# A change to a kernel

A Trainium2 kernel in raw Bass. Each change is traced through the code before it is run; then its result is given, and at the end why.

## The inputs

From the reference program:

~~~python
D_MODEL = 1024
BATCH = 1
SEQ = 256
DEPTH = 2
GLA_HEADS = 4
GLA_DK = 64
GLA_DV = 128
GLA_KEY = GLA_HEADS * GLA_DK
GLA_VAL = GLA_HEADS * GLA_DV
GATE_RANK = 16
GATE_NORMALIZER = 16.0
CHUNK = 64
CONV_CH = 512
CONV_WIDTH = 31
MIX_WIDTH = GLA_VAL + CONV_CH
IN_COLS = 2 * GLA_KEY + 2 * GLA_VAL + GATE_RANK + 2 * CONV_CH
D_FF = 2816
N_EXPERTS = 8
TOP_K = 2
N_DENSE = (DEPTH + 1) // 2
N_MOE = DEPTH // 2
EPS = 1e-6
kernel_name = "hybrid_gla_conformer_moe_trunk"
_drawn_inputs = setup_inputs
def setup_inputs(seed: int = 0) -> dict:
    key = jax.random.key(seed)
    ks = jax.random.split(key, 24)
    f32 = jnp.float32
    nrm = lambda k, s, sc: jax.random.normal(k, s, f32) * sc
    D = D_MODEL
    return {
        "x": jax.random.normal(ks[0], (BATCH, SEQ, D), f32),
        "ln1_w": 1.0 + nrm(ks[1], (DEPTH, D), 0.02),
        "w_in": nrm(ks[2], (DEPTH, D, IN_COLS), D ** -0.5),
        "w_gate_up": nrm(ks[3], (DEPTH, GATE_RANK, GLA_KEY), GATE_RANK ** -0.5),
        "b_gate": nrm(ks[4], (DEPTH, GLA_KEY), 0.1),
        "gla_norm_w": 1.0 + nrm(ks[5], (DEPTH, GLA_DV), 0.02),
        "conv_w": nrm(ks[6], (DEPTH, CONV_WIDTH, CONV_CH), CONV_WIDTH ** -0.5),
        "conv_b": nrm(ks[7], (DEPTH, CONV_CH), 0.02),
        "cn_w": 1.0 + nrm(ks[8], (DEPTH, CONV_CH), 0.02),
        "cn_b": nrm(ks[9], (DEPTH, CONV_CH), 0.02),
        "w_out": nrm(ks[10], (DEPTH, MIX_WIDTH, D), MIX_WIDTH ** -0.5),
        "ln2_w": 1.0 + nrm(ks[11], (DEPTH, D), 0.02),
        "wd_gate": nrm(ks[12], (N_DENSE, D, D_FF), D ** -0.5),
        "wd_up": nrm(ks[13], (N_DENSE, D, D_FF), D ** -0.5),
        "wd_down": nrm(ks[14], (N_DENSE, D_FF, D), D_FF ** -0.5),
        "w_router": nrm(ks[15], (N_MOE, D, N_EXPERTS), D ** -0.5),
        "we_gate": nrm(ks[16], (N_MOE, N_EXPERTS, D, D_FF), D ** -0.5),
        "we_up": nrm(ks[17], (N_MOE, N_EXPERTS, D, D_FF), D ** -0.5),
        "we_down": nrm(ks[18], (N_MOE, N_EXPERTS, D_FF, D), D_FF ** -0.5),
        "final_norm_w": 1.0 + nrm(ks[19], (D,), 0.02),
    }
def setup_inputs(seed=0):
    import zlib
    import numpy as np
    out = dict(_drawn_inputs(seed))
    spreads = {}
    factors = {}
    for name, (base, spread) in spreads.items():
        noise = np.random.default_rng([zlib.crc32(name.encode()), seed]).standard_normal(out[name].shape)
        drawn = base * np.exp(spread * noise) if base else spread * noise
        out[name] = __import__('jax').numpy.asarray(drawn.astype(out[name].dtype))
    for name, factor in factors.items():
        out[name] = (out[name] * factor).astype(out[name].dtype)
    return out
~~~

## The kernel

This version passes the check below. Parts that the changes do not touch are left out, as marked.

~~~python
from contextlib import ExitStack
import concourse.bass as bass
from concourse import mybir
F32 = mybir.dt.float32
F32R = mybir.dt.float32r
I32 = mybir.dt.int32
U8 = mybir.dt.uint8
ALU = mybir.AluOpType
ACT = mybir.ActivationFunctionType
AX = mybir.AxisListType.X
P = 128
UNIT = 2048
# ... lines 13 to 17 left out
def trunk(nc, x, ln1_w, w_in, w_gate_up, b_gate, gla_norm_w, conv_w, conv_b, cn_w, cn_b, w_out,
          ln2_w, wd_gate, wd_up, wd_down, w_router, we_gate, we_up, we_down, final_norm_w, out):
    _, T, D = x.shape
    L, _, IN_COLS = w_in.shape
    RANK, KEY = w_gate_up.shape[1:]
    DV = gla_norm_w.shape[1]
    TAPS, CH = conv_w.shape[1:]
    VAL = w_out.shape[1] - CH
    HEADS = VAL // DV
    DK = KEY // HEADS
    FF = wd_gate.shape[2]
    NE = w_router.shape[2]
    TT, KD, CT, KT = T // P, D // P, CH // P, KEY // P
    HALF = D // 2
# ... lines 32 to 47 left out
    def number_of(l, name):
        return BASE[l] + ORDER[l].index(name)
# ... lines 50 to 70 left out
    LATER_BY = [3] * (EC - 2) + [2, 2]
    PICK, SEL_AT = TURN[1], 7
# ... lines 73 to 79 stand in the diff
            return ctx.enter_context(nc.semaphore(name))
        def on(stack):
            return lambda name, shape, dt=F32: stack.enter_context(nc.sbuf_tensor(name, shape, dt))
        sb = on(ctx)
# ... lines 84 to 88 left out
        X = sb("X", [P, TT, D])
        s_t = ExitStack()
        t_mem = on(s_t)("t_mem", [P, 2, KD * T])
        s_t.close()
        t_hi = sb("t_hi", [P, KD, T], F32R)
        t_lo = sb("t_lo", [P, KD, T], F32R)
        lnw = sb("lnw", [P, D])
# ... lines 96 to 103 stand in the diff
        s_gr.close()
        gr_both = sb("gr_both", [P, L, KD, 2, RANK], F32R)
        gr_hi, gr_lo = gr_both[:, :, :, 0, :], gr_both[:, :, :, 1, :]
        wgu = sb("wgu", [2 * RANK, L, KEY])
        rt = sb("rt", [P, KD, NE])
# ... lines 109 to 113 left out
        dest_of = sb("dest_of", [P, NE, TT])
        dest_at = sb("dest_at", [P, 2], I32)
        meta = sb("meta", [P, 1 + EXTRA + 1], I32)
        number = sb("number", [P, EXTRA, NE])
        idle = sb("idle", [P, 40])
# ... lines 119 to 129 stand in the diff
        h = on(s1)("h", [P, TT, D])
        s1.close()
        s2 = ExitStack()
        sm = on(s2)
        qk = sm("qk", [P, 2, KT, T])
        o_sq = qk[:].rearrange("p a k t -> p (a k t)")
        qkE = [sm("qkE", [P, 2, KT, T])[:], lnw[:].rearrange("p (a k t) -> p a k t", a=2, k=KT)]
        og = qkE[0].rearrange("p a k t -> p (a k t)")
        Difs = sm("Difs", [P, 2, KT, T])
        cum = sm("cum", [P, KT, T])
        att = sm("att", [P, 2, 2 * TT, P])
# ... lines 141 to 155 stand in the diff
        sd = on(s3)
        dg = sd("dg", [P, 512])
# ... lines 158 to 182 left out
        before = se("before", [P, P])
# ... lines 184 to 187 left out
        YB = ctx.enter_context(nc.psum_tensor("YB", [P, 4, 512], F32))
        WBS = ctx.enter_context(nc.psum_tensor("WBS", [P, 4, 512], F32))
        WB = [WBS[:, i, :] for i in range(4)]
# ... lines 191 to 195 left out
        rows_ready, lnw_ready = sem("rows_ready"), sem("lnw_ready")
# ... lines 197 to 199 left out
        pool_step, consts_ready, turned_rows, params_ready = sem("pool_step"), sem("consts_ready"), sem("turned_rows"), sem("params_ready")
# ... lines 201 to 204 left out
        first_half_raw = sem("first_half_raw")
        added = sem("added")
# ... lines 207 to 216 stand in the diff
            "dif_ready", "decay_ready", "qkE_ready", "level_done", "level_read"))
        coarse_read = sem("coarse_read")
# ... lines 219 to 246 left out
        LEVELS = [P, 64, 32, 16, 8, 4, 2, 1, 0]
        COARSE, FINE = 3, 6
# ... lines 249 to 258 stand in the diff
        def in_bank(name):
            return YB[:, 2 + "QK".index(name), :] if name in "QK" else WB[IN_BANK[name]]
        def turn_bank(j, q):
            return WB[TURN_BANKS[j][q]]
        def o_banks(k):
            return WBS[:, k:k + 2, :].rearrange("p a c -> p (a c)")
        def slot_use(n):
# ... lines 266 to 277 stand in the diff
        wu_v = we_up[0].rearrange("e (k p) f -> e p k f", p=P)
        wd_v = we_down[0].rearrange("e (k p) n -> e p k n", p=P)
# ... lines 280 to 286 stand in the diff
            for t in range(TT):
                sp.dma_start(X[:, t, :], x[0, P * t:P * (t + 1), :]).then_inc(x_ready[t], 16)
            def load(n, src, k):
                slot, _ = slot_use(n)
                if n >= RAW:
                    sp.wait_ge(unit_used, used(n - RAW))
                if n == 0:
                    dst = raw[0][:].rearrange("p (k c) -> p k c", k=k)
                    sp.dma_start(dst[:, 0:k // 2], src[:, 0:k // 2]).then_inc(first_half_raw, 16)
                    sp.dma_start(dst[:, k // 2:], src[:, k // 2:]).then_inc(raw_ready[0], 16)
                    return
                sp.dma_start(raw[slot][:].rearrange("p (k c) -> p k c", k=k), src).then_inc(raw_ready[slot], 16)
            def load_mixer(l):
                for j, name in enumerate(ORDER[l]):
                    c0 = IN_AT[name]
                    load(BASE[l] + j, w_in[l, :, c0:c0 + 256].rearrange("(k p) c -> p k c", p=P), 8)
                    if l == 0 and j == 0:
                        for layer in range(L):
                            sp.dma_start(gr_raw[:, layer], w_in[layer, :, OFF_R:OFF_R + RANK].rearrange("(k p) c -> p k c", p=P)).then_inc(gr_ready, 16)
                    if l == 0 and j == 1:
                        for layer in range(L):
                            small(layer)
                        sp.dma_start(pv_rows[L * NPV:L * NPV + KD, :], ln2_w[1].rearrange("(k p) -> k p", p=P)).then_inc(rows_ready, 16)
                        for part in range(2):
                            sp.dma_start(wgu[RANK * part:RANK * (part + 1)], w_gate_up.rearrange("l r c -> r l c")).then_inc(small_ready, 16)
                        sp.dma_start(rt_raw[:], w_router[0].rearrange("(k p) e -> p k e", p=P)).then_inc(small_ready, 16)
# ... lines 313 to 325 left out
            def load_expert(e, item):
                for u, (what, c, part) in enumerate(plan):
# ... lines 328 to 332 left out
                    else:
                        w = wg_v if what == "gate" else wu_v
                        if u in LAST_UNITS:
                            ks = slice(4 * LAST_UNITS.index(u), 4 * LAST_UNITS.index(u) + 4)
                            both = raw[slot][:].rearrange("p (k c) -> p k c", k=4)
# ... lines 338 to 341 left out
                    sp.dma_start(raw[slot][:].rearrange("p (k c) -> p k c", k=k), src).then_inc(raw_ready[slot], 16)
            sp.wait_ge(unit_used, used(MOE0 - RAW))
            for e in range(NE):
                load_expert(e, e)
            sp.wait_ge(meta_ready, 1)
# ... lines 347 to 351 left out
            for t in range(TT):
                sp.wait_ge(normed, 4 * TT + [1, 3][t])
                sp.dma_start(out[0, P * t:P * (t + 1), :], h[:, t, :]).then_inc(out_stored, 16)
            sp.wait_ge(out_stored, 16 * TT)
        norm_weights = [ln1_w[0], ln2_w[0], ln1_w[1], ln2_w[1], final_norm_w]
        @block.gpsimd
        def _(pool):
            steps = [0]
            def step(ins):
                steps[0] += 1
                ins.then_inc(pool_step, 1)
                pool.wait_ge(pool_step, steps[0])
            step(pool.memset(ident[:], 0.0))
            step(pool.affine_select(out=ident[:], in_=ident[:], compare_op=ALU.not_equal, fill=1.0, base=0,
# ... lines 366 to 371 stand in the diff
                    m = mask_f[:, n, :].rearrange("p (b s) -> p b s", s=2 * s)[:, :, s:2 * s]
                    nb = P // (2 * s)
# ... lines 374 to 385 left out
                pool.memset(number[:, k, :], float(k + 1)).then_inc(consts_ready, 1)
            for l in range(L):
# ... lines 388 to 393 stand in the diff
                    pool.memset(lnw[:], 0.0).then_inc(pads_ready, 1)
                pool.wait_ge(h_turned, 8 * l + 4)
                pool.memset(qkE[0], 0.0).then_inc(pads_ready, 1)
                if l:
# ... lines 398 to 403 stand in the diff
                    pool.wait_ge(added, 3 * TT)
                    pool.affine_select(out=before[:], in_=ones[:], compare_op=ALU.is_ge, fill=0.0, base=0,
# ... lines 406 to 427 left out
            def load_rows(t):
                for rank in range(2):
                    r0 = 1 + T * rank + P * t
# ... lines 431 to 446 left out
        def _(act):
# ... lines 448 to 479 left out
            def after_unit(n):
                act.wait_ge(unit_used, used(n))
            def mixer(l):
                b = BASE[l]
                def decays(n):
                    Dif = Difs[:, n % 2]
                    act.wait_ge(dif_ready, 8 * l + n + 1)
                    if n == 0:
                        act.activation(Dif[:, :, 0:P], Dif[:, :, 0:P], ACT.Exp, scale=1.0 / 16.0)
                        act.activation(Dif[:, :, P:T], cum[:, :, P:T], ACT.Exp, scale=1.0 / 16.0).then_inc(decay_ready, 1)
                    else:
                        act.activation(Dif, Dif, ACT.Exp, scale=1.0 / 16.0).then_inc(decay_ready, 1)
                def v_half(g):
                    after_unit(number_of(l, f"V{g}"))
                    act.activation(v[:, :, 256 * g:256 * (g + 1)], in_bank(f"V{g}").rearrange("p (t c) -> p t c", t=TT),
                                   ACT.Copy).then_inc(v_ready, 1)
                def coarse(n):
# ... lines 497 to 500 left out
                    for r in range(2):
                        bank = YB[:, 2 * (n % 2) + r, :]
                        if n == 0:
                            act.activation(attx[:, r].rearrange("p a i -> p (a i)"), bank[:, 0:2 * P], ACT.Copy).then_inc(coarse_read, 1)
                            continue
                        for p0 in range(0, P, 2 * s):
                            act.activation(att[p0:p0 + s, r, :, p0 + s:p0 + 2 * s],
                                           bank.rearrange("p (a i) -> p a i", i=P)[p0:p0 + s, :, p0 // 2:p0 // 2 + s],
                                           ACT.Copy).then_inc(coarse_read, 1)
                def conv_gate(g):
                    after_unit(number_of(l, f"CB{g}"))
                    if g or l:
                        act.wait_ge(cu_ready, 2 * l + g)
                    if g == 0 and l:
# ... lines 515 to 533 stand in the diff
                preload(ACT.Exp)
                if l == 0:
                    act.wait_ge(params_ready, 1)
                act.wait_ge(logit_done, l + 1)
                for k in range(KT):
                    act.activation(Difs[:, 0, k, :], YB[:, 1, T * k:T * (k + 1)], ACT.Abs,
                                   bias=pv[:, l, PV_BG + k:PV_BG + k + 1]).then_inc(gate_abs, 1)
                act.wait_ge(gate_abs, KT * (l + 1))
                act.activation(Difs[:, 0], Difs[:, 0], ACT.Exp, scale=-1.0).then_inc(gate_exp, 1)
                act.wait_ge(gate_exp, l + 1)
                act.activation(Difs[:, 0], Difs[:, 0], ACT.Ln, bias=1.0).then_inc(gate_ln, 1)
# ... lines 545 to 559 left out
                act.activation(qk[:, 1].rearrange("p k t -> p (k t)"), in_bank("Q"), ACT.Copy, scale=DK ** -0.5).then_inc(qk_ready, 1)
                after_unit(number_of(l, "K"))
                act.activation(qk[:, 0].rearrange("p k t -> p (k t)"), in_bank("K"), ACT.Copy).then_inc(qk_ready, 1)
                act.wait_ge(pads_ready, 3 * (l + 1) + 1)
# ... lines 564 to 570 stand in the diff
                decays(3)
# ... lines 572 to 579 left out
                decays(5)
# ... lines 581 to 589 stand in the diff
                    after_unit(number_of(l, f"G{g}"))
                    act.activation(og[:, 512 * g:512 * (g + 1)], in_bank(f"G{g}"), ACT.Silu).then_inc(og_ready, 1)
                preload(ACT.Sqrt)
                act.wait_ge(o_done, l + 1)
                for t in range(TT):
                    act.activation(o_sq[:, 512 * t:512 * (t + 1)], WB[t], ACT.Square).then_inc(o_squared, 1)
                act.wait_ge(o_summed, TT * (l + 1))
                act.activation(o_ss[:], o_ss[:], ACT.Sqrt, scale=1.0 / DV, bias=eps[:]).then_inc(o_rooted, 1)
                act.wait_ge(o_turned, l + 1)
# ... lines 599 to 610 stand in the diff
                    act.wait_ge(c_centred, TT * l + t + 1)
                    act.activation(by_tile[t], acc[:, :, P * t:P * (t + 1)], ACT.Square).then_inc(c_squared, 1)
                for t in range(TT):
                    tok = slice(P * t, P * (t + 1))
                    act.wait_ge(c_varied, TT * l + t + 1)
                    act.activation(c_rms[:, tok], WB[SQUARE_BANK[t]][:, 0:P], ACT.Sqrt, scale=1.0 / CH, bias=eps[:]).then_inc(c_rooted, 1)
                preload(ACT.Silu)
                for t in range(TT):
                    act.wait_ge(c_scaled, TT * l + t + 1)
                    for c in range(CT):
                        act.activation(by_tile[t][:, c, :], acc[:, c, P * t:P * (t + 1)], ACT.Silu,
                                       scale=pv[:, l, PV_CW + c:PV_CW + c + 1], bias=pv[:, l, PV_CBB + c:PV_CBB + c + 1]).then_inc(c_silu, 1)
                    act.wait_ge(c_silu, CT * (TT * l + t + 1))
                    act.activation(t_hi[:, HEADS:HEADS + CT, P * t:P * (t + 1)], by_tile[t], ACT.Copy).then_inc(c_hi, 1)
                hi(b + N_MIX + 1)
            act.dma_start(lnw[0:KD, 0:P], ln1_w[0].rearrange("(k p) -> k p", p=P)).then_inc(first_lnw_ready, 16)
# ... lines 627 to 633 left out
            act.activation(w_hi[:, hi_slot(0), 0:UNIT // 2], raw[0][:, 0:UNIT // 2], ACT.Copy).then_inc(first_half_hi, 1)
# ... lines 635 to 662 left out
            done = 3
# ... lines 664 to 694 left out
            def expert(i, prev, stored=True):
                preload(ACT.Silu)
                for u in range(N_FF):
                    if u >= 2:
                        hi(MOE0 + u, i)
                    if u == 2 and prev is not None:
                        act.wait_ge(unit_used, i * N_FF + MOE0)
                        if stored:
                            if prev >= 2:
                                act.wait_ge(y_stored, 16 * (prev - 1))
                            act.activation(h[:, prev % 2, :], YB[:, 0:2, :].rearrange("p a c -> p (a c)"), ACT.Copy,
                                           scale=slot_gate[:]).then_inc(y_hi_ready, 1)
# ... lines 707 to 750 left out
        def _(dve):
# ... lines 752 to 765 left out
            def normalize(j, t):
# ... lines 767 to 775 left out
                dve.scalar_tensor_tensor(out=h[:, t, :], in0=X[:, t, :], scalar=rstd[:, t:t + 1], in1=weights,
                                         op0=ALU.mult, op1=ALU.mult).then_inc(normed, 1)
# ... lines 778 to 784 left out
            def residual(t):
                dve.tensor_tensor(X[:, t, :], X[:, t, :], YB[:, 2 * t:2 * t + 2, :].rearrange("p a c -> p (a c)"),
                                  ALU.add).then_inc(added, 1)
            def seam(j, n, behind_first=None):
# ... lines 789 to 794 left out
                after_unit(n)
                residual(1)
                normalize(j, 1)
# ... lines 798 to 828 stand in the diff
                        if w == 0:
                            dve.wait_ge(cu_ready, 2 * l + c // 2 + 1)
                            dve.tensor_scalar(acc[:, c, :], cu[:, c, 0:T], taps[:, l, 0, c:c + 1],
                                              pv[:, l, PV_CB + c:PV_CB + c + 1], ALU.mult, ALU.add).then_inc(conv_step[c], 1)
                        else:
                            dve.wait_ge(conv_step[c], TAPS * l + w)
                            dve.scalar_tensor_tensor(out=acc[:, c, :], in0=cu[:, c, w:w + T], scalar=taps[:, l, w, c:c + 1],
                                                     in1=acc[:, c, :], op0=ALU.mult, op1=ALU.add).then_inc(conv_step[c], 1)
                    done[0] += count
# ... lines 838 to 856 left out
                def decayed(n):
# ... lines 858 to 863 left out
                    dve.tensor_tensor(halves(qkE[n % 2], KT * T, s), halves(qk[:], KT * T, s), halves(Difs[:, n % 2], 0, s),
                                      ALU.mult).then_inc(qkE_ready, 1)
# ... lines 866 to 877 left out
                    dve.copy_predicated(dst, mask, src).then_inc(level_read, 1)
# ... lines 879 to 892 stand in the diff
                dve.tensor_copy(gr_t, YB[0:2 * RANK, 0, 0:T]).then_inc(gr_copied, 1)
# ... lines 894 to 913 left out
                differences(0)
# ... lines 915 to 921 stand in the diff
                    lo(b + 5)
                    conv(12)
# ... lines 924 to 926 left out
                differences(2)
# ... lines 928 to 933 stand in the diff
                lo(b + 9)
                conv(4)
# ... lines 936 to 949 left out
                level_read_out(5)
# ... lines 951 to 961 stand in the diff
                    dve.wait_ge(o_squared, TT * l + t + 1)
                    dve.tensor_reduce(o_ss[:, HEADS * t:HEADS * (t + 1)], o_sq[:, 512 * t:512 * (t + 1)].rearrange("p (a c) -> p a c", c=DV),
                                      AX, ALU.add).then_inc(o_summed, 1)
# ... lines 965 to 976 left out
                for g in range(2):
                    dve.wait_ge(mix_hi, 2 * l + g + 1)
                    dve.scalar_tensor_tensor(out=t_lo[:, 2 * g:2 * g + 2, :].rearrange("p h t -> p (h t)"),
                                             in0=WB[g], scalar=pv[:, l, PV_GN:PV_GN + 1],
# ... lines 981 to 997 stand in the diff
                    tok = slice(P * t, P * (t + 1))
                    dve.wait_ge(c_summed, TT * l + t + 1)
                    dve.scalar_tensor_tensor(out=acc[:, :, tok], in0=WB[SUM_BANK[t]][:, 0:P].unsqueeze(1).broadcast_to([P, CT, P]),
                                             scalar=-1.0 / CH, in1=acc[:, :, tok], op0=ALU.mult, op1=ALU.add).then_inc(c_centred, 1)
                lo_half(b + 12, 1)
                for t in range(TT):
# ... lines 1004 to 1007 left out
                    dve.tensor_tensor(acc[:, :, tok], acc[:, :, tok], c_rms[:, tok].unsqueeze(1).broadcast_to([P, CT, P]),
                                      ALU.mult).then_inc(c_scaled, 1)
                lo_half(b + 13, 0)
                for t in range(TT):
                    tok = slice(P * t, P * (t + 1))
                    dve.wait_ge(c_hi, TT * l + t + 1)
                    dve.tensor_tensor(t_lo[:, HEADS:HEADS + CT, tok], c_sq.rearrange("p (c t) -> p c t", c=CT)[:, :, tok],
                                      t_hi[:, HEADS:HEADS + CT, tok].bitcast(F32), ALU.subtract).then_inc(c_lo, 1)
# ... lines 1016 to 1021 left out
            dve.tensor_copy(lnw[:, P:P + KD], YB[:, 1, 0:KD]).then_inc(first_lnw_columns, 1)
            normalize(0, 0)
            normalize(0, 1)
            for half, made, ready in ((0, first_half_hi, first_half_lo), (1, hi_ready, lo_ready)):
                if half:
                    turned(0, 0)
                part = slice(UNIT // 2 * half, UNIT // 2 * (half + 1))
# ... lines 1029 to 1031 left out
            dve.wait_ge(small_hi, L)
# ... lines 1033 to 1039 left out
            def dense_act(c, n):
# ... lines 1041 to 1044 left out
                dve.tensor_tensor(dact[:], dg[:], WB[2 + c % 2][:], ALU.mult).then_inc(dact_ready, 1)
# ... lines 1046 to 1051 left out
            done = 3
            for c in range(CHUNKS):
                while done < gate_at[c] + RING - d0:
                    lo(d0 + done)
                    done += 1
# ... lines 1057 to 1062 stand in the diff
                lo(d0 + done)
                done += 1
# ... lines 1065 to 1074 left out
            for half in range(2):
# ... lines 1076 to 1080 left out
                part = X[:, 1, HALF * half:HALF * (half + 1)]
                dve.tensor_tensor(part, part, YB[:, 2 + half, :], ALU.add).then_inc([half_added, added][half], 1)
# ... lines 1083 to 1085 left out
            def step(ins):
                steps[0] += 1
                ins.then_inc(route_step, 1)
                dve.wait_ge(route_step, steps[0])
            chosen, score, first, prefer, sorted_lg, sorted_score, second, comb, place, over, rank = (rout[:, k] for k in range(1, 12))
# ... lines 1091 to 1305 left out
        def _(pe):
# ... lines 1307 to 1426 left out
            def logits(t, g):
# ... lines 1428 to 1430 left out
                for k in range(4 * g, 4 * g + 4):
                    cols = NE * (KD - k)
                    at0 = (KD * NE) * t
# ... lines 1434 to 1448 left out
            def mixer(l):
# ... lines 1450 to 1455 left out
                def channels(name, **more):
                    channels_unit(number_of(l, name), in_bank(name), **more)
                def tokens(name):
                    tokens_unit(number_of(l, name), in_bank(name))
                def tokens_tile(name, t, j=None, within=None):
# ... lines 1461 to 1484 stand in the diff
                        src = qkE[n % 2]
                    else:
                        src = qk
                    if 2 <= n < COARSE + 2:
                        pe.wait_ge(coarse_read, COARSE_READS[-1] * l + COARSE_READS[n - 2])
                    elif n >= 2:
                        pe.wait_ge(level_read, FINE * l + n - 1 - COARSE)
                    if n == 0:
                        pairs = [(hp, hp, slice(0, P), slice(P, T)) for hp in range(2)]
                    else:
                        pairs = [(2 * t + hp, hp, slice(P * t, P * (t + 1)), slice(P * t, P * (t + 1))) for t in range(TT) for hp in range(2)]
                    for place, hp, js, is_ in pairs:
                        for r in range(2):
                            rows = slice(DK * r, DK * (r + 1))
                            bank = YB[:, 2 * (n % 2) + r, :]
                            queries, width = src[rows, 1, hp, is_], P
                            if 1 <= n < 8:
                                queries, width = queries.rearrange("p (b w) -> p b w", w=2 * LEVELS[n])[:, :, LEVELS[n]:], P // 2
                            ins = pe.matmul(bank[:, P * place:P * place + width], src[rows, 0, hp, js], queries, start=True, stop=True)
                    ins.then_inc(level_done, 1)
# ... lines 1505 to 1527 left out
                narrow(YB[0:2 * RANK, 0, 0:T], gr_both[:, l], 2 * l).then_inc(gr_done, 1)
# ... lines 1529 to 1533 left out
                if l == 0:
                    pe.wait_ge(params_ready, 1)
# ... lines 1536 to 1545 left out
                pe.wait_ge(cu_ready, 2 * l + 1)
# ... lines 1547 to 1550 left out
                level(2)
                level(3)
                pe.wait_ge(cu_ready, 2 * (l + 1))
# ... lines 1554 to 1568 stand in the diff
                for hd in range(HEADS):
                    hp, r = divmod(hd, 2)
                    vs = slice(DV * hd, DV * (hd + 1))
                    pe.matmul(WB[0][:, vs], att[:, r, hp, :], v[:, 0, vs], start=True, stop=True)
# ... lines 1573 to 1579 stand in the diff
                        a = HEADS * t + hd
                        c0 = T * (hd % 2) + P * t
                        ins = pe.transpose(WB[hd // 2][:, c0:c0 + P], o_sq[:, DV * a:DV * (a + 1)], ident[:])
# ... lines 1583 to 1586 left out
                def channel_sums(g):
                    pe.wait_ge(acc_summed, 2 * l + g + 1)
# ... lines 1589 to 1593 left out
                for t in range(TT):
                    pe.wait_ge(c_squared, TT * l + t + 1)
                    for c in range(CT):
                        ins = pe.matmul(WB[SQUARE_BANK[t]][:, 0:P], ones[:], c_sq[:, T * c + P * t:T * c + P * (t + 1)],
                                        start=(c == 0), stop=(c == CT - 1))
                    ins.then_inc(c_varied, 1)
                down_unit(b + N_IN + 1, t_hi, t_lo, 2, False)
# ... lines 1601 to 1611 stand in the diff
            tokens_half(n, WB[0], 0, 1)
            tokens_half(n + 1, WB[2], 0, within=lambda: turn_h(1, 1))
            tokens_half(n, WB[0], 1, 1)
            tokens_half(n + 1, WB[2], 1)
# ... lines 1616 to 1682 left out
            def expert(i, prev, stored=True):
                for u, (what, c, part) in enumerate(plan):
# ... lines 1685 to 1697 left out
                    else:
# ... lines 1699 to 1710 left out
                        for k in range(2 if u < N_FF - 1 else 0):
                            f = 2 * part + k
                            first, last = c == 0 and f == 0, False
# ... lines 1714 to 1752 left out
            for half in range(2):
                pe.wait_ge(end_hi, half + 1)
                pe.wait_ge(end_lo, half + 1)
                for t in range(TT):
                    scatter(2 * t + half, WB[2 * t + half])
_INS = ['x', 'ln1_w', 'w_in', 'w_gate_up', 'b_gate', 'gla_norm_w', 'conv_w', 'conv_b', 'cn_w', 'cn_b', 'w_out',
        'ln2_w', 'wd_gate', 'wd_up', 'wd_down', 'w_router', 'we_gate', 'we_up', 'we_down', 'final_norm_w']
def kernel(**inputs):
# ... lines 1761 to 1767 stand in the diff
        arrays[f"in_{name}"] = a
        args.append(nc.dram_tensor(f"in_{name}", a.shape, mybir.dt.from_np(a.dtype), kind="ExternalInput").ap())
    out = nc.dram_tensor("out", inputs["x"].shape, F32, kind="ExternalOutput").ap()
# ... lines 1771 to 1773 left out
~~~

## The check

Each version is built for the chip and then run in the instruction-level simulator with its race detector on. The run must end, and the outputs must be finite and agree with the reference within bounds. A version can fail by a data race, a semaphore race, a deadlock, NaN or inf, wrong values, a read of memory that it has not written, or a refusal by the build. The simulator fills memory that was never written with NaN and refuses most reads of bytes that still belong to an earlier tile. The race detector takes semaphore waits and drains, with what follows from them, as order. Queue order serves between TensorE's matmuls and transposes, except in the row-tile case below; on another engine it does not order a compute instruction's write after an earlier compute instruction's read, whatever the distance. It also counts as data races, when nothing orders them, two engines on one PSUM bank and 32-partition quadrant, reads included; two matmuls from different row tiles of one tiling mode into one bank and quadrant; and two Pool instructions in which different Q7 cores both read or both write the same 16 partitions, the cores being counted from each operand's start partition. A wait on an engine's compute instruction covers its earlier compute instructions. Most reads of SBUF or PSUM bytes last written under another tensor's name are refused, padding included.

## Change 1, to the kernel above

~~~diff
--- before.py
+++ after.py
@@ -73,7 +73,8 @@
     LAST_UP = UP_END[EC - 1]
     EXTRA = (2 * T) // (P + 1)
     ITEMS = NE + EXTRA
-    DIAGS = 6
+    APART = 16
+    QS = APART // 4
     ctx = ExitStack()
     with ctx:
         def sem(name):
@@ -96,8 +97,10 @@
         ident = sb("ident", [P, P])
         ones = sb("ones", [P, P])
         masks = sb("masks", [P, 8, P], U8)
-        taps = sb("taps", [P, L, TAPS, CT])
+        taps = sb("taps", [P, L, TAPS, 2])
+        taps_x = sb("taps_x", [P, L, QS, 2 * 8])
         NPV = KT + 3 * CT + 1
+        ident4 = sb("ident4", [P, 32])
         pv = sb("pv", [P, L, NPV])
         s_gr = ExitStack()
         gr_mem = on(s_gr)("gr_mem", [P, L, 2 * KD * RANK])
@@ -119,11 +122,12 @@
         s0 = ExitStack()
         sc = on(s0)
         sc("beside_h", [P, TT, D])
-        tap_rows = sc("tap_rows", [P, L, P])
+        tap_rows = sc("tap_rows", [P, P])
         pv_rows = sc("pv_rows", [P, P])
         gr_raw = sc("gr_raw", [P, L, KD, RANK])
         rt_raw = sc("rt_raw", [P, KD, NE])
-        sc("beside_cu", [P, 2880])
+        shift_rows = sc("shift_rows", [P, P])
+        sc("beside_cu", [P, 2880 - P])
         mask_f = sc("mask_f", [P, 8, P])
         s0.close()
         s1 = ExitStack()
@@ -141,15 +145,16 @@
         attx = sm("attx", [P, 2, 2, P])
         v = sm("v", [P, TT, VAL])
         PAD = TAPS - 1
-        cu = sm("cu", [P, CT, PAD + T])
-        c_sq = cu[:].rearrange("p c t -> p (c t)")[:, 0:CT * T]
+        cu = sm("cu", [P, 2, PAD + T])
         acc = sm("acc", [P, CT, T])
+        shifted = sm("shifted", [P, 8, T + APART - 4])
+        shift_w = sm("shift_w", [P, QS, 8, 2, 32])
+        c_sq = shifted[:].rearrange("p c t -> p (c t)")[:, 0:CT * T]
         c_rms = cum[:, 0, :]
         gr_t = Difs[0:2 * RANK, 1, 0, :]
         cgate = acc[:, 2:4, :]
-        diag = sm("diag", [P, DIAGS, P])
         o_ss = sm("o_ss", [P, TT * HEADS])
-        acc_sum = diag[:, 0:4, :].rearrange("p (g a) j -> p g (a j)", g=2)
+        acc_sum = shifted[:].rearrange("p c t -> p (c t)")[:, CT * T:(CT + 2) * T].rearrange("p (g t) -> p g t", g=2)
         xT = [Difs[:].rearrange("p a k t -> p (a k t)"), att[:].rearrange("p r a i -> p (r a i)")]
         s2.close()
         s3 = ExitStack()
@@ -207,10 +212,11 @@
         half_done, half_added, x_turned, xT_ready = sem("half_done"), sem("half_added"), sem("x_turned"), sem("xT_ready")
         gr_done, gr_copied, logit_done = (sem(s) for s in ("gr_done", "gr_copied", "logit_done"))
         cgate_ready, cu_ready, pads_ready = (sem(s) for s in ("cgate_ready", "cu_ready", "pads_ready"))
-        diag_ready, diag_used = sem("diag_ready"), sem("diag_used")
+        shift_rows_ready, shift_pads, shifted_ready, conv_grouped = (sem(s) for s in (
+            "shift_rows_ready", "shift_pads", "shifted_ready", "conv_grouped"))
         conv_step = [sem(f"conv_step{c}") for c in range(2)]
-        pairs_ready, batch_ready, conv_done, conv_placed, conv_added, acc_summed = (sem(s) for s in (
-            "pairs_ready", "batch_ready", "conv_done", "conv_placed", "conv_added", "acc_summed"))
+        ident4_ready, shift_w_ready, conv_placed, conv_added, acc_summed = (sem(s) for s in (
+            "ident4_ready", "shift_w_ready", "conv_placed", "conv_added", "acc_summed"))
         gate_abs, gate_exp, gate_ln, gate_min, gate_sub, cum_ready = (sem(s) for s in ("gate_abs", "gate_exp", "gate_ln", "gate_min", "gate_sub", "cum_ready"))
         qk_ready, v_ready = sem("qk_ready"), sem("v_ready")
         dif_ready, decay_ready, qkE_ready, level_done, level_read = (sem(s) for s in (
@@ -249,10 +255,7 @@
         COARSE_READS = [2, 4, 8]
         PV_BG, PV_CB, PV_CW, PV_CBB, PV_GN = 0, KT, KT + CT, KT + 2 * CT, KT + 3 * CT
         DVE_CONV = [(c, w) for w in range(TAPS) for c in (0, 1)]
-        APART = 16
-        PAIRS = TAPS - (APART - 1)
-        PE_CONV = [(c, w) for c in (3, 2) for w in range(APART - 1, TAPS)]
-        BY_SCALAR, BATCH = PAIRS, PAIRS // 2
+        PE_CONV = [(g, h, q) for g in (1, 0) for h in range(2) for q in range(QS)]
         IN_BANK = {"V0": 0, "V1": 3, "CA0": 1, "CB0": 2, "CA1": 1, "CB1": 2, "G0": 0, "G1": 1}
         SUM_BANK, SQUARE_BANK = [0, 1], [2, 3]
         TURN_BANKS = [[0, 1, 2, 3], [0, 1, 1, 3], [0, 1, 1, 2], [0, 1, 2, 3]]
@@ -266,12 +269,6 @@
             return n % RAW, n // RAW + 1
         def ring(item):
             return RING if item is None or isinstance(item, int) else MOE_RING
-        def tap_pairs(l):
-            return gr_mem[:, l, 0:4 * PAIRS].rearrange("p (b w c) -> p b w c", b=2, c=2)
-        def ident64(l):
-            return gr_mem[:, l, KD * RANK:KD * RANK + 64]
-        def pair_batch(n):
-            return t_mem[:, n, HEADS * T:(HEADS + CT) * T].rearrange("p (w b j) -> p w b j", b=2, j=64)
         def hi_slot(n, item=None):
             return (n - MOE0 + (N_FF * item if isinstance(item, int) else 0)) % ring(item)
         wg_v = we_gate[0].rearrange("e (k p) f -> e p k f", p=P)
@@ -280,7 +277,7 @@
         @block.sync
         def _(sp):
             def small(l):
-                sp.dma_start(tap_rows[0:TAPS * CT, l, :], conv_w[l].rearrange("w (c p) -> (w c) p", p=P)).then_inc(rows_ready, 16)
+                sp.dma_start(tap_rows[2 * TAPS * l:2 * TAPS * (l + 1), :], conv_w[l, :, 0:2 * P].rearrange("w (c p) -> w c p", p=P)).then_inc(rows_ready, 16)
                 for src, at0, k in ((b_gate, PV_BG, KT), (conv_b, PV_CB, CT), (cn_w, PV_CW, CT), (cn_b, PV_CBB, CT), (gla_norm_w, PV_GN, 1)):
                     r = l * NPV + at0
                     sp.dma_start(pv_rows[r:r + k, :], src[l].rearrange("(c p) -> c p", p=P)).then_inc(rows_ready, 16)
@@ -366,6 +363,15 @@
                                     pattern=[[-1, P]], channel_multiplier=1))
             step(pool.memset(eps[:], EPS))
             step(pool.memset(ones[:], 1.0))
+            step(pool.memset(shift_rows[:], 0.0))
+            for l in range(L):
+                for q in range(QS):
+                    for v_ in range(2):
+                        w0 = APART - 1 + 4 * q - APART * v_
+                        s0_ = max(0, -w0)
+                        r0 = 64 * l + 16 * q + v_
+                        pool.dma_start(shift_rows[r0:r0 + 15:2, 32 * s0_:P].rearrange("p (s c) -> p s c", c=32),
+                                       conv_w[l, w0 + s0_:w0 + 4, 2 * P:CH].rearrange("s (b c) -> b s c", c=32)).then_inc(shift_rows_ready, 16)
             step(pool.memset(mask_f[:], 0.0))
             for n, s in enumerate(LEVELS[1:]):
                 if s:
@@ -388,6 +394,7 @@
                 if l:
                     pool.wait_ge(added, 2 * TT)
                 pool.memset(cu[:, :, 0:PAD], 0.0).then_inc(pads_ready, 1)
+                pool.memset(shifted[:, :, 0:APART - 1], 0.0).then_inc(shift_pads, 1)
                 pool.memset(att[:], 0.0).then_inc(pads_ready, 1)
                 if l == 0:
                     pool.wait_ge(first_lnw_spread, 1)
@@ -398,6 +405,13 @@
                     pool.wait_ge(pads_ready, 3 + 3 * l)
                     for k in range(2 * TT):
                         pool.dma_start(y_rows[1 + P * k:1 + P * (k + 1), :], att[:].rearrange("p r a i -> p (r a i)")).then_inc(zeros_stored, 16)
+                pool.wait_ge(shift_pads, l + 1)
+                pool.wait_ge(cu_ready, 2 * (l + 1))
+                for g in (1, 0):
+                    for b in range(4):
+                        for s_ in range(4):
+                            pool.dma_start(shifted[32 * s_:32 * (s_ + 1), 4 * g + b, APART - 1 - s_:],
+                                           acc[32 * b:32 * (b + 1), 2 + g, 0:T - 3 + s_]).then_inc(shifted_ready, 16)
                 pool.wait_ge(level_done, 9 * (l + 1))
                 pool.dma_start(lnw[:], norm_weights[2 * l + 1].partition_broadcast(P)).then_inc(lnw_ready, 16)
                 if l:
@@ -515,19 +529,6 @@
                         act.wait_ge(c_silu, CT * l)
                     act.activation(cgate, in_bank(f"CB{g}").rearrange("p (c t) -> p c t", c=2),
                                    ACT.Sigmoid).then_inc(cgate_ready, 1)
-                made = [0]
-                def diagonals(count):
-                    for c, w in PE_CONV[made[0]:min(made[0] + count, BY_SCALAR)]:
-                        m = BY_SCALAR * l + made[0]
-                        if m >= DIAGS:
-                            act.wait_ge(diag_used, m - DIAGS + 1)
-                        if made[0] == 0:
-                            act.wait_ge(pairs_ready, l + 1)
-                        for b in range(2):
-                            ins = act.activation(diag[:, made[0] % DIAGS, 64 * b:64 * (b + 1)], ident64(l), ACT.Copy,
-                                                 scale=tap_pairs(l)[:, b, w - (APART - 1), c - 2:c - 1])
-                        ins.then_inc(diag_ready, 1)
-                        made[0] += 1
                 if l:
                     hi(b + 4)
                     hi(b + 5)
@@ -564,7 +565,6 @@
                 v_half(0)
                 hi(b + 8)
                 decays(2)
-                diagonals(DIAGS)
                 v_half(1)
                 hi(b + 9)
                 coarse(0)
@@ -581,9 +581,7 @@
                 hi(b + 12)
                 decays(6)
                 hi(b + 13)
-                diagonals(3)
                 decays(7)
-                diagonals(7)
                 preload(ACT.Silu)
                 act.wait_ge(level_done, 9 * l + 7)
                 for g in range(2):
@@ -599,12 +597,13 @@
                 for g in range(2):
                     act.activation(t_hi[:, 2 * g:2 * g + 2, :].rearrange("p h t -> p (h t)"), WB[g], ACT.Copy,
                                    scale=pv[:, l, PV_GN:PV_GN + 1]).then_inc(mix_hi, 1)
-                act.wait_ge(conv_done, l + 1)
-                for r in range(2):
-                    rows = slice(64 * r, 64 * (r + 1))
-                    for c in (2, 3):
-                        act.activation(acc[rows, c, :], WB[2 + r][rows, T * (c - 2):T * (c - 1)], ACT.Identity,
-                                       bias=pv[rows, l, PV_CB + c:PV_CB + c + 1]).then_inc(conv_placed, 1)
+                for i, g in enumerate((1, 0)):
+                    act.wait_ge(conv_grouped, 2 * l + i + 1)
+                    for h_ in range(2):
+                        for j in range(2):
+                            rows = slice(64 * h_ + 32 * j, 64 * h_ + 32 * (j + 1))
+                            act.activation(acc[rows, 2 + g, :], WB[2 + g][64 * j:64 * j + 32, T * h_:T * (h_ + 1)], ACT.Identity,
+                                           bias=pv[rows, l, PV_CB + 2 + g:PV_CB + 3 + g]).then_inc(conv_placed, 1)
                 hi(b + N_MIX)
                 by_tile = [c_sq.rearrange("p (c t) -> p c t", c=CT)[:, :, P * t:P * (t + 1)] for t in range(TT)]
                 for t in range(TT):
@@ -798,31 +797,23 @@
                 turned(j, 1)
             def after_unit(n):
                 dve.wait_ge(unit_used, used(n))
+            def conv_weights(l, g):
+                if l:
+                    dve.wait_ge(conv_grouped, 2 * l)
+                else:
+                    dve.wait_ge(ident4_ready, 1)
+                shape = [P, QS, 8, 32]
+                some = taps_x[:, l, :, 8 * g:8 * (g + 1)]
+                dve.tensor_tensor(shift_w[:, :, 4 * g:4 * (g + 1)].rearrange("p q b v j -> p q (b v) j"),
+                                  ident4[:].unsqueeze(1).unsqueeze(1).broadcast_to(shape),
+                                  some.unsqueeze(3).broadcast_to(shape), ALU.mult).then_inc(shift_w_ready, 1)
             def mixer(l):
                 b = BASE[l]
                 def conv_input(g):
                     dve.wait_ge(cgate_ready, 2 * l + g + 1)
                     dve.wait_ge(pads_ready, 3 * (l + 1) + 1)
-                    dve.tensor_tensor(cu[:, 2 * g:2 * g + 2, PAD:], cgate, in_bank(f"CA{g}").rearrange("p (c t) -> p c t", c=2),
+                    dve.tensor_tensor(acc[:, 2:4, :] if g else cu[:, :, PAD:], cgate, in_bank(f"CA{g}").rearrange("p (c t) -> p c t", c=2),
                                       ALU.mult).then_inc(cu_ready, 1)
-                def make_pairs():
-                    low, high = tap_pairs(l)[0:64], tap_pairs(l)[64:P]
-                    first, rest = taps[0:64, l], taps[64:P, l]
-                    dve.memset(low[:, 1, 0, :], 0.0)
-                    dve.memset(high[:, 0, 0, :], 0.0)
-                    dve.tensor_copy(low[:, 0], first[:, APART - 1:TAPS, 2:4])
-                    dve.tensor_copy(low[:, 1, 1:PAIRS], first[:, 0:PAIRS - 1, 2:4])
-                    dve.tensor_copy(high[:, 0, 1:PAIRS], rest[:, 0:PAIRS - 1, 2:4])
-                    dve.tensor_copy(high[:, 1], rest[:, APART - 1:TAPS, 2:4])
-                    dve.tensor_tensor(ident64(l), ident[:, 0:64], ident[:, 64:P], ALU.add).then_inc(pairs_ready, 1)
-                def pairs(n):
-                    if n == 0:
-                        after_unit(number_of(l, "G1"))
-                        dve.wait_ge(pairs_ready, l + 1)
-                    shape = [P, BATCH, 2, 64]
-                    some = tap_pairs(l)[:, :, BATCH * n:BATCH * (n + 1), 0].rearrange("p b w -> p w b")
-                    dve.tensor_tensor(pair_batch(n), ident64(l).unsqueeze(1).unsqueeze(1).broadcast_to(shape),
-                                      some.unsqueeze(3).broadcast_to(shape), ALU.mult).then_inc(batch_ready, 1)
                 done = [0]
                 def conv(count):
                     for c, w in DVE_CONV[done[0]:done[0] + count]:
@@ -879,14 +870,17 @@
                 if l:
                     lo(b + 4)
                 if l == 0:
-                    dve.wait_ge(turned_rows, L + 1)
-                    dve.tensor_copy(taps[:].rearrange("p l w c -> p (l w c)"), YB[:, 2, 0:L * TAPS * CT])
-                    ln_at = L * (TAPS * CT + NPV)
+                    dve.wait_ge(turned_rows, 3)
+                    dve.tensor_copy(taps[:].rearrange("p l w c -> p (l w c)"), YB[:, 2, P:P + L * TAPS * 2])
+                    dve.tensor_copy(taps_x[:].rearrange("p l q b -> p (l q b)"), YB[:, 2, 0:P])
+                    dve.tensor_reduce(ident4[:], ident[:].rearrange("p (s j) -> p j s", s=4), AX, ALU.add).then_inc(ident4_ready, 1)
+                    pv_at = 2 * P
+                    ln_at = pv_at + L * NPV
                     dve.wait_ge(small_ready, 16 * 3)
                     dve.tensor_tensor(rt[:], rt_raw[:], YB[:, 2, ln_at:ln_at + KD].unsqueeze(2).broadcast_to([P, KD, NE]),
                                       ALU.mult).then_inc(router_ready, 1)
                     dve.tensor_copy(pv[:].rearrange("p l c -> p (l c)"),
-                                    YB[:, 2, L * TAPS * CT:L * (TAPS * CT + NPV)]).then_inc(params_ready, 1)
+                                    YB[:, 2, pv_at:pv_at + L * NPV]).then_inc(params_ready, 1)
                 if l == 0:
                     dve.wait_ge(router_ready, 1)
                 dve.wait_ge(gr_done, l + 1)
@@ -915,7 +909,6 @@
                 differences(1)
                 lo(b + 6 if l else b + 4)
                 conv_input(0)
-                make_pairs()
                 if l:
                     conv(24)
                 else:
@@ -928,6 +921,9 @@
                 differences(3)
                 lo(b + 7)
                 conv(2 if l else 14)
+                if l == 0:
+                    conv_weights(0, 1)
+                    conv_weights(0, 0)
                 lo(b + 8)
                 decayed(2)
                 differences(4)
@@ -951,11 +947,9 @@
                 decayed(7)
                 conv(2)
                 level_read_out(6)
-                pairs(0)
                 level_read_out(7)
                 conv(4)
                 level_read_out(8)
-                pairs(1)
                 lo(b + 11)
                 conv(2)
                 for t in range(TT):
@@ -981,17 +975,20 @@
                                              in1=t_hi[:, 2 * g:2 * g + 2, :].rearrange("p h t -> p (h t)").bitcast(F32),
                                              op0=ALU.mult, op1=ALU.subtract).then_inc(mix_lo, 1)
                 conv(len(DVE_CONV))
-                dve.wait_ge(conv_done, l + 1)
-                for c in range(2):
-                    dve.wait_ge(conv_step[c], TAPS * (l + 1))
-                dve.tensor_tensor(acc_sum[:, 0], acc[:, 0, :], acc[:, 1, :], ALU.add).then_inc(acc_summed, 1)
-                for r in range(2):
-                    rows, others = slice(64 * r, 64 * (r + 1)), slice(64 * (1 - r), 64 * (2 - r))
-                    dve.wait_ge(conv_placed, 4 * l + 2 * (r + 1))
-                    part = acc[rows, 2:4, APART:T]
-                    dve.tensor_tensor(part, part, WB[2 + r][others, :].rearrange("p (c t) -> p c t", c=2)[:, :, 0:T - APART],
-                                      ALU.add).then_inc(conv_added, 1)
-                dve.wait_ge(conv_added, 2 * (l + 1))
+                for i, g in enumerate((1, 0)):
+                    if i:
+                        dve.wait_ge(conv_grouped, 2 * (l + 1))
+                        for c in range(2):
+                            dve.wait_ge(conv_step[c], TAPS * (l + 1))
+                        dve.tensor_tensor(acc_sum[:, 0], acc[:, 0, :], acc[:, 1, :], ALU.add).then_inc(acc_summed, 1)
+                    for h_ in range(2):
+                        for j in range(2):
+                            dve.wait_ge(conv_placed, 8 * l + 4 * i + 2 * h_ + j + 1)
+                            rows = slice(64 * h_ + 32 * j, 64 * h_ + 32 * (j + 1))
+                            part = acc[rows, 2 + g, APART:T]
+                            dve.tensor_tensor(part, part, WB[2 + g][64 * j + 32:64 * j + 64, T * h_:T * (h_ + 1) - APART],
+                                              ALU.add).then_inc(conv_added, 1)
+                dve.wait_ge(conv_added, 8 * (l + 1))
                 dve.tensor_tensor(acc_sum[:, 1], acc[:, 2, :], acc[:, 3, :], ALU.add).then_inc(acc_summed, 1)
                 lo_half(b + 12, 0)
                 for t in range(TT):
@@ -1057,6 +1054,8 @@
                 if c == CHUNKS - 1:
                     lo(d0 + done)
                     done += 1
+                if c in (3, 4):
+                    conv_weights(1, 4 - c)
                 dense_act(c, up_at[c])
                 dense_turn(c)
             while done < N_FF + 4:
@@ -1461,24 +1460,21 @@
                     tokens_half(number_of(l, name), in_bank(name), t, j, within)
                 done = [0]
                 def conv(count):
-                    for c, w in PE_CONV[done[0]:done[0] + count]:
-                        n = done[0]
-                        if n < BY_SCALAR:
-                            pe.wait_ge(diag_ready, BY_SCALAR * l + n + 1)
-                            both = diag[:, n % DIAGS, :]
-                        else:
-                            k = n - BY_SCALAR
-                            pe.wait_ge(batch_ready, 2 * l + k // BATCH + 1)
-                            both = pair_batch(k // BATCH)[:, k % BATCH].rearrange("p b j -> p (b j)")
-                        for r in range(2):
-                            rows = slice(64 * r, 64 * (r + 1))
-                            ins = pe.matmul(WB[2 + r][:, T * (c - 2):T * (c - 1)], both[rows, :], cu[rows, c, w:w + T],
-                                            start=(w == APART - 1), stop=(w == TAPS - 1))
-                        if n < BY_SCALAR:
-                            ins.then_inc(diag_used, 1)
-                        elif n == len(PE_CONV) - 1:
-                            ins.then_inc(conv_done, 1)
+                    for g, h_, q in PE_CONV[done[0]:done[0] + count]:
+                        if done[0] == 0:
+                            pe.wait_ge(shifted_ready, 16 * 32 * l + 16 * 16)
+                            pe.wait_ge(shift_w_ready, 2 * l + 1)
+                        if done[0] == 2 * QS:
+                            pe.wait_ge(shifted_ready, 16 * 32 * (l + 1))
+                            pe.wait_ge(shift_w_ready, 2 * (l + 1))
+                        for j in range(2):
+                            at0 = 4 * g + 2 * h_ + j
+                            ins = pe.matmul(WB[2 + g][64 * j:64 * (j + 1), T * h_:T * (h_ + 1)],
+                                            shift_w[:, q, at0].rearrange("p v j -> p (v j)"), shifted[:, at0, 4 * q:4 * q + T],
+                                            start=(q == 0), stop=(q == QS - 1))
                         done[0] += 1
+                        if done[0] % (2 * QS) == 0:
+                            ins.then_inc(conv_grouped, 1)
                 def level(n):
                     if n < 8:
                         pe.wait_ge(qkE_ready, 8 * l + n + 1)
@@ -1554,15 +1550,15 @@
                 tokens("G1")
                 level(4)
                 pe.wait_ge(v_ready, 2 * (l + 1))
+                conv(1)
+                level(5)
+                conv(1)
+                level(6)
+                conv(1)
+                level(7)
+                conv(2)
+                level(8)
                 conv(3)
-                level(5)
-                conv(3)
-                level(6)
-                conv(3)
-                level(7)
-                conv(3)
-                level(8)
-                conv(4)
                 pe.wait_ge(coarse_read, COARSE_READS[-1] * (l + 1))
                 pe.wait_ge(level_read, FINE * (l + 1))
                 pe.wait_ge(og_ready, 2 * (l + 1))
@@ -1573,7 +1569,7 @@
                     pe.matmul(WB[1][:, vs], attx[:, r, hp, :], v[:, 0, vs], start=True, stop=False)
                     ins = pe.matmul(WB[1][:, vs], att[:, r, 2 + hp, :], v[:, 1, vs], start=False, stop=True)
                 ins.then_inc(o_done, 1)
-                conv(12)
+                conv(6)
                 pe.wait_ge(o_gated, l + 1)
                 for hd in range(HEADS):
                     for t in range(TT):
@@ -1601,11 +1597,12 @@
                 last_two(2 * l + 1, b + N_IN + 2, [(t_hi, t_lo, HEADS), (t_hi, t_lo, HEADS + 2)])
             def turn_params():
                 pe.wait_ge(rows_ready, 16 * (6 * L + 1))
-                for l in range(L):
-                    n = TAPS * CT
-                    pe.transpose(YB[:, 2, n * l:n * (l + 1)], tap_rows[0:n, l, :], ident[0:n, 0:n]).then_inc(turned_rows, 1)
+                pe.wait_ge(shift_rows_ready, 16 * 4 * QS)
+                pe.transpose(YB[:, 2, 0:P], shift_rows[:], ident[:]).then_inc(turned_rows, 1)
+                n = L * TAPS * 2
+                pe.transpose(YB[:, 2, P:P + n], tap_rows[0:n, :], ident[0:n, 0:n]).then_inc(turned_rows, 1)
                 m = L * NPV + KD
-                pe.transpose(YB[:, 2, L * n:L * n + m], pv_rows[0:m, :], ident[0:m, 0:m]).then_inc(turned_rows, 1)
+                pe.transpose(YB[:, 2, 2 * P:2 * P + m], pv_rows[0:m, :], ident[0:m, 0:m]).then_inc(turned_rows, 1)
             pe.wait_ge(pool_step, 4)
             mixer(0)
             n = DENSE0
@@ -1761,7 +1758,7 @@
     import numpy as np
     import concourse.bacc as bacc
     from concourse.bass_utils import run_bass_kernel_spmd
-    nc = bacc.Bacc("TRN2", target_bir_lowering=False, num_devices=1)
+    nc = bacc.Bacc("TRN2", target_bir_lowering=False, num_devices=1, dynamic_dma_scratch_size=4096)
     arrays, args = {}, []
     for name in _INS:
         a = np.ascontiguousarray(inputs[name])
~~~

### Trace

1. Hunks in order, with T=256, L=2, TAPS=31:
   - Constants: `DIAGS` goes; `APART=16`, `QS=4`.
   - Buffers: `taps` [P,2,31,2]; new `taps_x` [P,2,4,16], `ident4` [P,32], `shift_rows` [P,P], `shifted` [P,8,268], `shift_w` [P,4,8,2,32]. `cu` is halved, `diag` removed, and `c_sq`/`acc_sum` move into `shifted`.
   - Semaphores: `diag_*`, `pairs_ready`, `batch_ready`, `conv_done` go; `shift_rows_ready`, `shift_pads`, `shifted_ready`, `conv_grouped`, `ident4_ready`, `shift_w_ready` come.
   - sync: `tap_rows` load reshaped.
   - Pool: 16 DMAs into `shift_rows`; pad memset; 32 DMAs per layer from `acc` into `shifted`.
   - ACT: diagonals removed; 8 placements per layer.
   - DVE: `conv_weights`, `conv_input`, parameter copies, 8 adds per layer.
   - PE: 16 conv steps of two matmuls into WB[3], then WB[2]; three parameter transposes.
   - Builder: DMA scratch 4096.

2. Space. The s2 floats after, with the tensors' sizes summed: qk 1024, qkE 2048, Difs 3072, cum 3584, att 4608, attx 5120, v 6144, cu 6716, acc 7740, shifted 9884, shift_w 11932, o_ss 11940. Before, the end was 9088. Growth is about 2852 floats = 11408 B, plus about 36 floats = 144 B for taps/taps_x/ident4. That is about 11552 B, less than 12288 B if the scratch was the usual 16 KiB. The other overlays are left out, so the full total cannot be formed.

3. Do the s0 overlays break? `shift_rows` lies at floats 2624..2752, inside `Difs[:, 1]`; `gr_t` starts at 2560. The first write there is `tensor_copy(gr_t, ...)`, after `dve.wait_ge(turned_rows, 3)` and `router_ready`, so its PE and DVE readers are finished. `shifted` starts past the end of s0 at 6528.

4. Parameter rows. `w0 = APART - 1 + 4 * q - APART * v_`: v_=0 gives 15,19,23,27; v_=1 gives -1,3,7,11. Only q=0, v_=1 has `s0_`=1, leaving its first 32 columns zero from the stepped memset. Rows are 64l+16q+2b+v, at most 113+14=127. There are 16 DMAs, so 256 = `16 * 4 * QS`, a wait on the total. Transposes land in columns 0..128, 128..252 and 256..294 of YB bank 2, matching the DVE reads.

5. The `tap_rows` load has destination [62,128] and source [31,2,128]. Element order agrees, w then c then p. The Trainium skill does not say that the builder wants equal shapes; no finding is rested on it, though it stays a doubt.

6. Convolution values. Partition 32s+c, index i of `shifted` holds u[i-15+s]. The DMA width 268-15+s = 253+s equals `T - 3 + s_`. The memset 0:15 covers the heads 0..14-s, and `pool.wait_ge(shift_pads, l + 1)` orders the overlap. The matmul reads i=4q+t, so u[t+4q+s-15]. Tap v=0 is 15+4q+s, which wants u[t+w-30]: equal. Tap v=1 is 16 lower, so its result belongs 16 later: `acc[rows, 2 + g, APART:T]` adds columns 0..240. Channel block b=4g+2h+j goes to rows 64h+32j. The numbers agree.

7. `conv_weights`: operands are [P,4,8,32], three free dimensions. `ident4_ready` covers the earlier `taps_x` copy. For layer 1, the wait `conv_grouped` 2 closes the overwrite of `shift_w`; DVE at chunks 3 and 4 makes g=1, then g=0, the order PE's counts 3 and 4 assume. Whether dense buffers reach `shift_w` is left out.

8. PSUM. Group h=0 in WB[2+g] finishes its four q before h=1 starts, so a `start` clears only bits no longer needed. ACT reads partitions 64j..64j+32, DVE 64j+32..64j+64: different quadrants of one bank, which may be accessed together. g=1 uses WB[3] while PE fills WB[2]. `v_ready` 2(l+1) and `cu_ready` cover the earlier occupants. ACT's bias begins at another partition than its PSUM input; each has its own start address.

9. Counts. Printed conv calls: 1+1+1+2+3+6=14 of 16. The old ones gave 28 of 32, so a later call in lines left out ran the rest; slicing clamps it. `conv_placed` reaches 8 per layer, `conv_added` 8.

10. Is Pool stuck? Its `cu_ready` wait needs only DVE and ACT work that precedes conv, and no printed wait closes a cycle with `level_done`.

11. What do the two waits on `shifted_ready` mean? Pool runs `for g in (1, 0): for b in range(4): for s_ in range(4): pool.dma_start(...).then_inc(shifted_ready, 16)`. That is 16 DMAs for g=1, then 16 for g=0, with no wait between, all on one semaphore. PE's first wait is `shifted_ready, 16 * 32 * l + 16 * 16`: 256 in layer 0, 768 in layer 1. It intends "the g=1 sixteen have landed".

12. Does anything make 256 mean that? The DMA page of the Trainium skill states that DMAs are not ordered even on one queue, that each of 16 engines posts its own increment, and that two DMAs in flight sharing a semaphore can let an earlier threshold pass early. Fifteen g=1 DMAs (240) plus one g=0 DMA (16) also reach 256. After the g=1 DMAs Pool needs neither PE progress nor a wait to issue the g=0 DMAs, so they can be in flight when PE waits.

13. Is there another order? `shift_w_ready` concerns weights only, and `conv_grouped` comes after the matmuls. None names the g=1 DMAs. Totals such as `rows_ready` 16*13 and the second wait 16*32*(l+1) are sound; this mid-count is not. The same doubt reaches `shifted[:, 4..7]` read by PE, and `acc[:, 3]` rewritten by ACT after `conv_grouped` while a late g=1 DMA may still read it.

14. `acc_sum` and `c_sq` are written after `conv_grouped` 2(l+1), which follows the full 512 count, so they close.

15. Weighing: arithmetic, banks and overlays hold on the printed lines. The mid-count wait of 256 among 32 unordered DMAs can be met by different increments in layer 0; the data hazards in step 13 follow from it. The forecast is a semaphore race on `shifted_ready`; the remaining doubts are whether the detector takes one queue's DMAs as ordered, and the shapes of step 5.

Verdict before the run: it fails with a semaphore race (chance of passing: 30 in 100).

### Result

The version failed with a semaphore race.

~~~text
SemaphoreRace: PE (I-6027) waits for semaphore $157 shifted_ready >= 256, which can be met by Pool (I-1089) (incremented it to 16), Pool (I-1090) (incremented it to 32), Pool (I-1091) (incremented it to 48), Pool (I-1092) (incremented it to 64), Pool (I-1093) (incremented it to 80), Pool (I-1094) (incremented it to 96), Pool (I-1095) (incremented it to 112), Pool (I-1096) (incremented it to 128), Pool (I-1097) (incremented it to 144), Pool (I-1098) (incremented it to 160), Pool (I-1099) (incremented it to 176), Pool (I-1100) (incremented it to 192), Pool (I-1101) (incremented it to 208), Pool (I-1102) (incremented it to 224), Pool (I-1103) (incremented it to 240), Pool (I-1104) (incremented it to 256) and also by Pool (I-1098) (incremented it to 160), Pool (I-1099) (incremented it to 176), Pool (I-1100) (incremented it to 192), Pool (I-1101) (incremented it to 208), Pool (I-1102) (increm
~~~

## Trying a fix

Steps 11 and 12 found it: PE's `shifted_ready` >= 256 can be met by Pool I-1098 onward, past I-1104, where the message is cut. A repair must order the g=0 increments after the g=1 sixteen; one Pool wait covers both layers without another semaphore.

~~~diff
--- before.py
+++ after.py
@@ -409,4 +409,6 @@
                 pool.wait_ge(cu_ready, 2 * (l + 1))
                 for g in (1, 0):
+                    if g == 0:
+                        pool.wait_ge(shifted_ready, 16 * 32 * l + 16 * 16)
                     for b in range(4):
                         for s_ in range(4):
~~~

The g=0 DMAs start after Pool's wait for 256 in layer 0 and 768 in layer 1, so their increments follow those that PE counts. The full counts stay 512 and 1024. Pool's wait needs only DMAs already issued, so it adds no cycle, tensor or semaphore. The remaining risk is a second fault that the first hid, such as an overlay of `shift_w` with dense buffers in left-out lines. Chance of passing: 80 in 100.

The patched version passed the check.

The patched version passed, so with Pool's wait only the g=1 increments of each layer can complete that layer's partial count; it was not run on a chip. The cause's "past I-1104" is not shown: the second set is printed only from I-1098 to I-1102. The fault is cured with more order than needed: no g=0 DMA overlaps a g=1 DMA any more, and Pool itself is held. A semaphore for each g, waited for by PE, would keep that overlap, so the try's "must order" is too strong.

## Why change 1 failed

The rule comes from the message and from the DMA page of the Trainium skill: DMAs are unordered even on one queue, and two in flight on one semaphore can fill each other's count. Before the change no DMA stood between `conv_input` and the matmuls: PE read `cu`, which DVE's `conv_input` had written.

A chip could be harmed: the matmuls could read `shifted[:, 4..7]` before a late g=1 DMA lands and use stale or partial data (not run).

The trace in hindsight. Steps 11 and 12 decided it, and they hold. Step 10 says too much with "only DVE and ACT work": `conv_input` also waits for Pool's own `pads_ready` and reads banks that PE's CA matmuls fill; all of that comes earlier, so its answer stands. The pass of the patched version settles, for the build and the simulator, the doubt of step 5 over the `tap_rows` shapes, the open space total of step 2 and, as far as a fault goes, the dense buffers of step 7. The message settles step 15's doubt: the detector does not take the increments of one queue's DMAs on this semaphore as ordered. Step 9 rested on a conv call in lines left out. The hazards on `shifted` and `acc` in step 13 follow from the same wait, and Pool's added wait closes them, since 256 in layer 0 and 768 in layer 1 now require all the g=1 DMAs.

To carry over. When a change lets a consumer start after the first part of a batch of DMAs, check that the partial wait has its own semaphore, or that the later DMAs are issued only after that wait's set has landed; otherwise, while later DMAs on the same semaphore may be in flight, a mid-count names no particular DMA.
